# A change to a kernel

A Trainium2 kernel in Tile. Each change is traced through the code before it is run; then its result is given, and at the end why.

## The inputs

From the reference program:

~~~python
D_MODEL = 1024
BATCH = 1
SEQ = 1024
DEPTH = 2
N_MIXERS = 2
N_A_LAYERS = (DEPTH + 1) // 2
N_B_LAYERS = DEPTH // 2
DN_HEADS = 8
DN_HEAD_DIM = 128
DN_KEY = DN_HEADS * DN_HEAD_DIM
DN_VAL = DN_HEADS * DN_HEAD_DIM
DN_QKV = 2 * DN_KEY + DN_VAL
DN_IN = DN_QKV + DN_VAL + 2 * DN_HEADS
DN_CONV = 4
DN_CHUNK = 64
CF_CH = D_MODEL
CF_KERNEL = 31
FF_DIM = 4 * D_MODEL
ALPHA = (2.0 * DEPTH) ** 0.25
BETA_INIT = (8.0 * DEPTH) ** -0.25
N_MOD = 6
LN_EPS = 1e-5
RMS_EPS = 1e-6
L2_EPS = 1e-6
kernel_name = "hybrid_gdn_conformer_deepnorm_adaln"
_drawn_inputs = setup_inputs
def setup_inputs(seed: int = 0) -> dict:
    key = jax.random.key(seed)
    ks = jax.random.split(key, 24)
    nrm = jax.random.normal
    f32 = jnp.float32
    x = nrm(ks[0], (BATCH, SEQ, D_MODEL), f32)
    c = nrm(ks[1], (BATCH, D_MODEL), f32)
    ada_w = nrm(ks[2], (DEPTH, D_MODEL, N_MOD * D_MODEL), f32) * (0.1 * D_MODEL ** -0.5)
    ada_b = nrm(ks[3], (DEPTH, N_MOD * D_MODEL), f32) * 0.01
    ln_g = 1.0 + 0.01 * nrm(ks[4], (DEPTH, 2, D_MODEL), f32)
    ln_b = 0.01 * nrm(ks[5], (DEPTH, 2, D_MODEL), f32)
    dn_w_in = nrm(ks[6], (N_A_LAYERS, D_MODEL, DN_IN), f32) * D_MODEL ** -0.5
    dn_conv_w = nrm(ks[7], (N_A_LAYERS, DN_CONV, DN_QKV), f32) * DN_CONV ** -0.5
    dn_a_log = jnp.log(jax.random.uniform(ks[8], (N_A_LAYERS, DN_HEADS), f32, 1.0, 16.0))
    dt = jnp.exp(jax.random.uniform(ks[9], (N_A_LAYERS, DN_HEADS), f32, float(np.log(1e-3)), float(np.log(1e-1))))
    dn_dt_bias = dt + jnp.log(-jnp.expm1(-dt))
    dn_norm_w = 1.0 + 0.01 * nrm(ks[10], (N_A_LAYERS, DN_HEAD_DIM), f32)
    dn_w_out = nrm(ks[11], (N_A_LAYERS, DN_VAL, D_MODEL), f32) * (BETA_INIT * DN_VAL ** -0.5)
    cf_w_in = nrm(ks[12], (N_B_LAYERS, D_MODEL, 2 * CF_CH), f32) * D_MODEL ** -0.5
    cf_dw_w = nrm(ks[13], (N_B_LAYERS, CF_KERNEL, CF_CH), f32) * CF_KERNEL ** -0.5
    cf_dw_b = 0.01 * nrm(ks[14], (N_B_LAYERS, CF_CH), f32)
    cf_ln_g = 1.0 + 0.01 * nrm(ks[15], (N_B_LAYERS, CF_CH), f32)
    cf_ln_b = 0.01 * nrm(ks[16], (N_B_LAYERS, CF_CH), f32)
    cf_w_out = nrm(ks[17], (N_B_LAYERS, CF_CH, D_MODEL), f32) * (BETA_INIT * CF_CH ** -0.5)
    ff_w1 = nrm(ks[18], (DEPTH, D_MODEL, FF_DIM), f32) * D_MODEL ** -0.5
    ff_w2 = nrm(ks[19], (DEPTH, FF_DIM, D_MODEL), f32) * (BETA_INIT * FF_DIM ** -0.5)
    return {"x": x, "c": c, "ada_w": ada_w, "ada_b": ada_b, "ln_g": ln_g, "ln_b": ln_b,
            "dn_w_in": dn_w_in, "dn_conv_w": dn_conv_w, "dn_a_log": dn_a_log,
            "dn_dt_bias": dn_dt_bias, "dn_norm_w": dn_norm_w, "dn_w_out": dn_w_out,
            "cf_w_in": cf_w_in, "cf_dw_w": cf_dw_w, "cf_dw_b": cf_dw_b, "cf_ln_g": cf_ln_g,
            "cf_ln_b": cf_ln_b, "cf_w_out": cf_w_out, "ff_w1": ff_w1, "ff_w2": ff_w2}
def setup_inputs(seed=0):
    import zlib
    import numpy as np
    out = dict(_drawn_inputs(seed))
    spreads = {}
    factors = {'ada_b': 4.273,
     'ln_g': 2.77,
     'dn_norm_w': 36.327,
     'cf_dw_b': 8.0,
     'cf_ln_g': 64.0,
     'cf_ln_b': 64.0,
     'ln_b': 6.63}
    for name, (base, spread) in spreads.items():
        noise = np.random.default_rng([zlib.crc32(name.encode()), seed]).standard_normal(out[name].shape)
        drawn = base * np.exp(spread * noise) if base else spread * noise
        out[name] = __import__('jax').numpy.asarray(drawn.astype(out[name].dtype))
    for name, factor in factors.items():
        out[name] = (out[name] * factor).astype(out[name].dtype)
    return out
~~~

## The kernel

This version passes the check below. Parts that the changes do not touch are left out, as marked.

~~~python
from contextlib import ExitStack
import numpy as np
import concourse.bass as bass
import concourse.tile as tile
from concourse import mybir
from concourse._compat import with_exitstack
F32 = mybir.dt.float32
F32R = mybir.dt.float32r
AF = mybir.ActivationFunctionType
ALU = mybir.AluOpType
PSUM = bass.MemoryType.PSUM
DRAM = bass.MemoryType.DRAM
P = 128
D = 1024
S = 1024
KT = D // P
HALF = 512
NH = 8
NCH = S // P
NC2 = NCH // 2
CONV = 4
CFK = 31
FF = 4096
ALPHA = 4.0 ** 0.25
LN_EPS = 1e-5
RMS_EPS = 1e-6
L2_EPS = 1e-6
NB = 16
SKEW0 = 2
SKEW1 = 6
C_ADAB = 0
C_LNG = C_ADAB + 96
C_LNB = C_LNG + 32
C_CONV = C_LNB + 32
C_NORM = C_CONV + 96
C_DW = C_NORM + 1
C_DWB = C_DW + 8 * CFK
C_CG = C_DWB + 8
C_CB = C_CG + 8
NCOLS = C_CB + 8
K_ID = 0
K_TRI = 1
K_STR = 2
K_LOW = 3
NCONST = 4
CONSTW = NCONST * P + NB * NB + 8
_mark = lambda s: None
@with_exitstack
def tile_hybrid(ctx, tc, xT, c, adaT, cols, rows, gates, w_gate, w_first, w_dn, w_dno, w_cf, w_cfo,
                w_1, w_2, consts, out):
    nc = tc.nc
    ve, sc, te, gp = nc.vector, nc.scalar, nc.tensor, nc.gpsimd
    uid = [0]
    def nm(s):
        uid[0] += 1
        return f"{s}_{uid[0]}"
    class Bufs:
        def __init__(self, name, **tags):
            self.stack = ExitStack()
            self.pool, self.tags = self.stack.enter_context(tc.tile_pool(name=name, bufs=1)), tags
        def __call__(self, tag, n=HALF, dt=F32, p=P):
            return self.pool.tile([p, n] if isinstance(n, int) else [p] + n, dt, name=nm(tag), tag=tag,
                                  bufs=self.tags.get(tag, 1))
        def close(self):
            self.stack.close()
    cb = Bufs("const")
    hb = Bufs("act", tz=3, lo=20)
    wb = Bufs("weights", raw=3, whi=2, wlo=2)
    sm = Bufs("small", st=2, mv=2, rs=2, nb=2, ssn=2, nk=2, br2=6, eq=6, gl=6, ss=3, Rt=2, vt=2)
    dr = ctx.enter_context(tc.tile_pool(name="dr", bufs=1, space=DRAM))
    pstack = ExitStack()
    banks = {}
    def psum_phase(**tags):
        pstack.close()
        banks["pool"] = pstack.enter_context(tc.tile_pool(name=nm("psum"), bufs=1, space=PSUM))
# ... lines 76 to 82 stand in the diff
        return slice(hf * HALF, (hf + 1) * HALF)
    mod = [[cb(f"mod{l}_{j}", KT) for j in range(6)] for l in range(2)]
    condb = cb("condb", D)
    def raw_tile(ap):
        raw = wb("raw", 1024)
        nc.sync.dma_start(raw, ap)
        return raw
    def ada(l, j, k):
        raw = raw_tile(adaT[l, j * KT + k])
        ve.tensor_tensor_reduce(out=raw, in0=raw, in1=condb, op0=ALU.mult, op1=ALU.add,
                                scale=1.0, scalar=0.0, accum_out=mod[l][j][:, k:k + 1])
        a = C_ADAB + l * 48 + j * KT + k
        m = mod[l][j][:, k:k + 1]
        ve.scalar_tensor_tensor(m, m, 1.0 if j in (1, 2, 4, 5) else 0.0, col[:, a:a + 1], op0=ALU.add, op1=ALU.add)
    ada_left = [(l, j, k) for l, j in ((0, 2), (0, 3), (0, 4), (0, 5), (1, 0), (1, 1), (1, 2), (1, 3), (1, 4), (1, 5))
                for k in range(KT)]
    def ada_some(n):
        for _ in range(min(n, len(ada_left))):
            ada(*ada_left.pop(0))
    def load_w(ap):
        raw = raw_tile(ap)
        hi = wb("whi", 1024, F32R)
        sc.copy(hi, raw)
        lo = wb("wlo", 1024, F32R)
        ve.tensor_tensor(lo, raw, hi.bitcast(F32), op=ALU.subtract)
        return hi, lo
    def mm3(ps, w, off, acts, first=True, last=True):
        n = len(acts)
        for i, (ah, al) in enumerate(acts):
            s_ = slice(off + i * P, off + (i + 1) * P)
            te.matmul(ps, lhsT=w[0][:, s_], rhs=ah, start=(first and i == 0), stop=False)
            te.matmul(ps, lhsT=w[0][:, s_], rhs=al, start=False, stop=False)
            te.matmul(ps, lhsT=w[1][:, s_], rhs=ah, start=False, stop=(last and i == n - 1))
    H = [[None] * KT, [None] * KT]
    AX = [[None] * KT, [None] * KT]
    def ax_tile(k, hf):
        return hb(f"ax{k}_{hf}")
    def lo_of(lo, x32, hi):
        ve.tensor_tensor(lo, x32, hi.bitcast(F32), op=ALU.subtract)
    def put_h(k, hf, hi_op, x32):
        hi, lo = hb(f"hh{k}_{hf}", dt=F32R), hb("lo", dt=F32R)
        hi_op(hi)
        lo_of(lo, x32, hi)
        H[hf][k] = (hi, lo)
    def power(o, i, e):
# ... lines 128 to 133 stand in the diff
    col = cb("col", NCOLS)
    nc.sync.dma_start(col, cols)
    def h0(k, hf):
        t = hb("tz")
        nc.sync.dma_start(t, xT[k][:, half_of(hf)])
        s_, b_ = mod[0][1][:, k:k + 1], mod[0][0][:, k:k + 1]
# ... lines 140 to 146 stand in the diff
        h0(k, 0)
        w = load_w(w_first[k])
        for n, ps in enumerate(first):
            mm3(ps, w, n * P, [H[0][k]], k == 0, k == KT - 1)
    kcl = cb("kcl", CONSTW)
    nc.sync.dma_start(kcl, consts)
    kc = kcl[:, 0:NCONST * P].rearrange("p (n m) -> p n m", m=P)
    low16 = kc[:, K_LOW, :]
    eye = kcl[:, NCONST * P:NCONST * P + NB * NB]
    blk_mask = kcl[:, NCONST * P + NB * NB:]
    gate_c = cb("gate_c", [2, NH])
    nc.sync.dma_start(gate_c, gates.rearrange("(o a) h -> o a h", o=1).broadcast_to([P, 2, NH]))
    ident = kc[:, K_ID, :]
    ones = cb("ones", 1)
    gp.memset(ones, 1.0)
    expo = {}
    for e in (0.5, -0.5):
# ... lines 164 to 172 stand in the diff
    hist = dp("hist", [24, CONV - 1])
    gp.memset(hist, 0.0)
    states = [dp(f"S{h}", P) for h in range(NH)]
    beta, gam, negam, kdec, gdr = {}, {}, {}, {}, {}
    def v3(t):
        return t.rearrange("p (c m) -> p c m", m=P)
    def bc_col(t2d):
        return t2d.unsqueeze(2).broadcast_to(VC)
    def flat(t):
        return t.rearrange("p h c -> p (h c)")
    def token_gates(hf):
        if hf == 0:
            ps = first[0]
        else:
            gw = load_w(w_gate)
            ps = bank("pd")
# ... lines 189 to 194 stand in the diff
        gv = gps[:, 0:64].rearrange("p (c t h) -> p t h c", t=2, h=NH)
        def tile_(name):
            return dp(f"{name}{hf}", [NH, NC2])
# ... lines 198 to 217 stand in the diff
        te.matmul(ps[:, n:2 * n], lhsT=kc[:, K_STR, :], rhs=flat(gcol), start=True, stop=True)
        gm, ng, kd = [tile_(x) for x in ("gam", "negam", "kdec")]
        ve.tensor_copy(flat(gm), ps[:, 0:n])
# ... lines 221 to 226 stand in the diff
        ve.tensor_copy(grow, ps[0:n, 0:P])
# ... lines 228 to 241 stand in the diff
        if hf == 0:
            gp.tensor_copy(hist[:, nt, :], pre[:, HALF:])
        a = db(tag)
        b_ = C_CONV + nt * CONV
        sc.activation(a, ps, AF.Copy, scale=col[:, b_ + 3:b_ + 4])
        for j in range(3):
# ... lines 248 to 267 stand in the diff
        br2 = sm("br2", NC2)
        ve.reciprocal(br2, ssn[:, 0, :])
# ... lines 270 to 285 stand in the diff
            te.matmul(g[:, blk(j)], lhsT=k[:, blk(j)], rhs=k[:, blk(j)], start=True, stop=True)
# ... lines 287 to 311 stand in the diff
            t = T[:, 0:i + 1, i + 1:]
# ... lines 313 to 353 stand in the diff
                              start=True, stop=True)
# ... lines 355 to 363 stand in the diff
            ch = hf * NC2 + j
            cs = blk(j)
            if ch == 0:
                Rt = vn[:, cs]
            else:
                pp = bank("ps")
# ... lines 370 to 430 stand in the diff
    lb = Bufs("ln", tl=2)
    def ln_stats(r, tt):
        st = sm("st", [2, 6])
        pss = []
        for g in range(2):
            ps = bank("pp")
            for j in range(4):
                te.transpose(ps[:, blk(j)], r[g * 4 + j][:, blk(tt)], ident)
            ve.bn_stats(st[:, g, :], ps)
            pss.append(ps)
        mv = sm("mv", 2)
        ve.bn_aggr(mv, st)
        rs = sm("rs", 1)
        gp.tensor_scalar(rs, mv[:, 1:2], LN_EPS, None, op0=ALU.add)
        power(rs, rs, -0.5)
        nb = sm("nb", 1)
        ve.scalar_tensor_tensor(nb, mv[:, 0:1], -1.0, rs, op0=ALU.mult, op1=ALU.mult)
        return mv, rs, nb, pss
    def ln_tok(r, tt):
        _, rs, nb, pss = ln_stats(r, tt)
        xn = [hb("lo"), hb("lo")]
        for g in range(2):
            sc.activation(xn[g], pss[g], AF.Identity, bias=nb, scale=rs)
        return xn
    def ln_back(r, evac):
        xs = [ln_tok(r, tt) for tt in range(4)]
        for k in range(KT):
            ps = bank("ps")
            for tt in range(4):
                te.transpose(ps[:, blk(tt)], xs[tt][k // 4][:, blk(k % 4)], ident)
            evac(k, ps)
    def mod_cols(l, which):
        a = (l * 2 + which) * KT
        g, b = col[:, C_LNG + a:C_LNG + a + KT], col[:, C_LNB + a:C_LNB + a + KT]
        shift, scale = (mod[l][3], mod[l][4]) if which == 0 else (mod[l + 1][0], mod[l + 1][1])
        o = cb(f"lnc{l}_{which}", [4, KT])
        ve.tensor_mul(o[:, 0], g, scale)
        ve.tensor_mul(o[:, 1], b, scale)
        ve.tensor_add(o[:, 1], o[:, 1], shift)
        ve.tensor_scalar(o[:, 2], g, ALPHA, None, op0=ALU.mult)
        ve.tensor_scalar(o[:, 3], b, ALPHA, None, op0=ALU.mult)
        return o
    def ln_mod(hf, o):
        r = list(AX[hf])
        def evac(k, ps):
            sg, sb, ag, ab = [o[:, i, k:k + 1] for i in range(4)]
            h32 = lb("tl")
            ve.tensor_scalar(h32, ps, sg, sb, op0=ALU.mult, op1=ALU.add)
            put_h(k, hf, lambda hi: sc.activation(hi, ps, AF.Identity, bias=sb, scale=sg), h32)
# ... lines 480 to 492 stand in the diff
        for f in range(4):
            w = load_w(w_1[l, ci * 4 + f])
            ada_some(per)
            for hf in halves:
                ps = bank("pd")
                mm3(ps, w, 0, H[hf])
                r = hb("tz")
                sc.activation(r, ps, AF.Relu)
                s_ = mb("ts")
                hi, lo = mb("xh", dt=F32R), mb("xl", dt=F32R)
                sc.activation(hi, r, AF.Square)
                if len(halves) == 1:
                    sc.activation(s_, r, AF.Square)
                else:
                    ve.scalar_tensor_tensor(s_, ps, 0.0, r, op0=ALU.max, op1=ALU.mult)
                lo_of(lo, s_, hi)
                hid[hf].append((hi, lo))
        return hid
    def mlp_down(l, ci, hid, per=0):
        _mark(f'm{l}_dn{tuple(hid)}')
        for dp_ in range(KT // 2):
            w = load_w(w_2[l, ci, dp_])
            if dp_ % 2:
                ada_some(per)
            for j in range(2):
                for hf in hid:
                    ps = bank("pd")
                    mm3(ps, w, j * 512, hid[hf])
                    resid(ps, dp_ * 2 + j, hf, mod[l][5])
# ... lines 522 to 538 stand in the diff
    for ci in range(1, SKEW0):
        mlp(mb, 0, ci, 0, 1, per=2)
    mb.close()
    mb = Bufs("cf", xh=4, xl=4, ts=2, cv=10, u=5)
    CV = [[None] * KT, [None] * KT]
    chist = cb("chist", [KT, CFK - 1])
    gp.memset(chist, 0.0)
    def cf_in(hf, ct):
        _mark(f'cfin{hf}')
        wv, wg = load_w(w_cf[ct]), load_w(w_cf[KT + ct])
        pv, pg = bank("pd"), bank("pd")
        mm3(pv, wv, 0, H[hf])
        mm3(pg, wg, 0, H[hf])
        sg = hb("tz")
        sc.activation(sg, pg, AF.Sigmoid)
        u = mb("u", HALF + CFK - 1)
        gp.tensor_copy(u[:, 0:CFK - 1], chist[:, ct, :])
        ve.tensor_tensor(u[:, CFK - 1:], pv, sg, op=ALU.mult)
        if hf == 0:
            gp.tensor_copy(chist[:, ct, :], u[:, HALF:])
        _mark(f'conv{hf}')
        at = tc.cur_priority
        tc.cur_priority = at + 4000
        cv = mb("cv")
        b_ = C_DW + ct * CFK
        sc.activation(cv, u[:, CFK - 1:], AF.Identity, bias=col[:, C_DWB + ct:C_DWB + ct + 1],
                      scale=col[:, b_ + CFK - 1:b_ + CFK])
        for j in range(CFK - 1):
            ve.scalar_tensor_tensor(cv, u[:, j:j + HALF], col[:, b_ + j:b_ + j + 1], cv, op0=ALU.mult, op1=ALU.add)
        tc.cur_priority = at
        CV[hf][ct] = cv
    def ln_silu(hf):
        _mark(f'lncf{hf}')
        def evac(k, ps):
            s_ = lb("tl")
            sc.activation(s_, ps, AF.Silu, bias=col[:, C_CB + k:C_CB + k + 1], scale=col[:, C_CG + k:C_CG + k + 1])
            put_h(k, hf, lambda hi: sc.copy(hi, s_), s_)
        ln_back(CV[hf], evac)
    def cf_out(hf):
        _mark(f'cfo{hf}')
        out_proj(w_cfo, mod[1][2], hf)
        _mark(f'ln10_{hf}')
        ln_mod(hf, o10)
    def ln01(hf):
        _mark(f'ln01_{hf}')
        ln_mod(hf, o01)
    def pieces(l, ci, hf):
        h_ = {}
        def up():
            h_.update(mlp_up(mb, l, ci, (hf,)))
        return [up, lambda: mlp_down(l, ci, h_)]
    for ci in range(SKEW0, 8):
        mlp(mb, 0, ci, 0, per=1)
    ada_some(100)
    o01, o10 = mod_cols(0, 1), mod_cols(1, 0)
    ln01(0)
    fill = [p_ for ci in range(SKEW0, 8) for p_ in pieces(0, ci, 1)]
    for p_ in fill[:2]:
        p_()
    fill = fill[2:]
    cf_in(0, 0)
    for ct in range(1, KT):
        cf_in(0, ct)
        fill.pop(0)()
    while len(fill) > 2:
        fill.pop(0)()
    ln_silu(0)
    for p_ in fill:
        p_()
    ln01(1)
    cf_out(0)
    fill = [p_ for ci in range(SKEW1) for p_ in pieces(1, ci, 0)]
    for ct in range(4):
        cf_in(1, ct)
    for ct in range(4, KT):
        fill.pop(0)()
        cf_in(1, ct)
    while len(fill) > 3:
        fill.pop(0)()
    ln_silu(1)
    fill.pop(0)()
    cf_out(1)
    fill.pop(0)()
    fill.pop(0)()
# ... lines 623 to 625 left out
    mb = Bufs("mlp1", xh=8, xl=8, ts=2)
# ... lines 627 to 630 left out
    for i in range(2):
        for g in range(2):
            nc.sync.dma_start(rw[i][g], rows[i:i + 1, half_of(g)].broadcast_to([P, HALF]))
    def ln_last(hf, tt):
        _mark(f'fin{hf}')
        mv, rs, nb, pss = ln_stats(AX[hf], tt)
        t0 = (hf * 4 + tt) * P
        xn = [hb("lo"), hb("lo")]
        ve.scalar_tensor_tensor(xn[0], pss[0], mv[:, 0:1], rw[0][0], op0=ALU.subtract, op1=ALU.mult)
        sc.activation(xn[1], pss[1], AF.Identity, bias=nb, scale=rs)
        ve.scalar_tensor_tensor(xn[0], xn[0], rs, rw[1][0], op0=ALU.mult, op1=ALU.add)
        gp.tensor_tensor(xn[1], xn[1], rw[0][1], op=ALU.mult)
        gp.tensor_tensor(xn[1], xn[1], rw[1][1], op=ALU.add)
        for g in range(2):
            nc.sync.dma_start(out[t0:t0 + P, half_of(g)], xn[g])
# ... lines 646 to 648 left out
    for q in range(2):
        qs = slice(q * 256, (q + 1) * 256)
        _mark('m1_last')
        for dp_ in range(KT // 2):
            w = load_w(w_2[1, 7, dp_])
            for j in range(2):
                ps = bank("pd")
                k = dp_ * 2 + j
                mm3(ps[:, 0:256], w, j * 512, [(a[:, qs], b[:, qs]) for a, b in hid[1]])
                ve.scalar_tensor_tensor(AX[1][k][:, qs], ps[:, 0:256], mod[1][5][:, k:k + 1], AX[1][k][:, qs],
                                        op0=ALU.mult, op1=ALU.add)
# ... lines 660 to 664 left out
    for b in (sm, wb, hb, cb):
# ... lines 666 to 669 left out
def _cols(v):
    return v.reshape(-1, P).T
def _consts():
    i = np.arange(P)
    r, c_ = i[:, None], i[None, :]
    m = [r == c_, r <= c_, r > c_, ((r // NB) % 2 == 1) & (c_ // NB == r // NB - 1),
         np.broadcast_to(np.eye(NB).reshape(1, -1), (P, NB * NB)), r // NB == np.arange(8)[None, :]]
    return np.concatenate([a.astype(np.float32) for a in m], axis=1)
def layout(x, c, ada_w, ada_b, ln_g, ln_b, dn_w_in, dn_conv_w, dn_a_log, dn_dt_bias,
           dn_norm_w, dn_w_out, cf_w_in, cf_dw_w, cf_dw_b, cf_ln_g, cf_ln_b, cf_w_out, ff_w1, ff_w2):
    cols = np.concatenate([
# ... lines 681 to 683 left out
        cf_dw_w[0].reshape(CFK, KT, P).transpose(2, 1, 0).reshape(P, KT * CFK),
# ... lines 685 to 687 left out
    return {
        "xT": x[0].T.reshape(KT, P, S),
# ... lines 690 to 693 left out
        "gates": np.stack([dn_a_log[0], dn_dt_bias[0]]),
        "w_gate": _wtiles(wg)[0],
        "w_first": np.concatenate([wg] + [dn_w_in[0][:, n * P:(n + 1) * P] for n in (8, 0, 16, 9, 1, 17, 10)],
                                  axis=1).reshape(KT, P, 1024),
        "w_dn": _wtiles(dn_w_in[0][:, :4096]),
        "w_dno": _wtiles(dn_w_out[0]),
# ... lines 700 to 705 left out
def kernel(**inputs):
# ... lines 707 to 711 left out
    for name, a in layout(**{k: np.asarray(v) for k, v in inputs.items()}).items():
        a = np.ascontiguousarray(a)
        arrays[f"in_{name}_dram"] = a
        args.append(nc.dram_tensor(f"in_{name}_dram", a.shape, mybir.dt.from_np(a.dtype), kind="ExternalInput").ap())
    args.append(nc.dram_tensor("out_0_dram", (S, D), F32, kind="ExternalOutput").ap())
# ... lines 717 to 720 left out
~~~

## The check

Each version is built for the chip and then run in the instruction-level simulator with its race detector on. The run must end, and the outputs must be finite and agree with the reference within bounds. A version can fail by a data race, a semaphore race, a deadlock, NaN or inf, wrong values, a read of memory that it has not written, or a refusal by the build. The simulator fills memory that was never written with NaN and refuses most reads of bytes that still belong to an earlier tile. Tile gives a tile its slot at its first write; tiles of one tag take their slots in the order in which the code first writes them, while other ready work may be reordered; a deadlock over slots is found when the kernel is built.

## Change 1, to the kernel above

~~~diff
--- before.py
+++ after.py
@@ -76,7 +76,7 @@
         banks.update(tags)
     def bank(tag):
         return banks["pool"].tile([P, HALF], F32, name=nm(tag), tag=tag, bufs=banks[tag])
-    psum_phase(pd=2, pp=2, pi0=1, pi1=1, ps=2)
+    psum_phase(pd=2, pp=2, pi=2, ps=2)
     def blk(j):
         return slice(j * P, (j + 1) * P)
     def half_of(hf):
@@ -128,6 +128,26 @@
         gp.tensor_tensor(o, i, expo[e][:, 0:i.shape[1]], op=ALU.pow)
     def resid(ps, k, hf, g):
         ve.scalar_tensor_tensor(AX[hf][k], ps, g[:, k:k + 1], AX[hf][k], op0=ALU.mult, op1=ALU.add)
+    def x_again(k, hf):
+        AX[hf][k] = ax_tile(k, hf)
+        nc.sync.dma_start(AX[hf][k], xT[k][:, half_of(hf)])
+        gp.tensor_scalar(AX[hf][k], AX[hf][k], ALPHA, None, op0=ALU.mult)
+    def out_tile(w_dram, g, k, hf, per=0):
+        w = load_w(w_dram[k])
+        ada_some(per)
+        ps = bank("pd")
+        for j in range(KT):
+            mm3(ps, w, j * P, [H[hf][j]], j == 0, j == KT - 1)
+            if j < KT - 1:
+                yield
+        resid(ps, k, hf, g)
+        yield
+    def run(g):
+        for _ in g:
+            pass
+    def out_proj(w_dram, g, hf, per=0):
+        for k in range(KT):
+            run(out_tile(w_dram, g, k, hf, per))
     _mark('ada0')
     nc.sync.dma_start(condb, c.broadcast_to([P, D]))
     sc.activation(condb, condb, AF.Silu)
@@ -140,7 +160,7 @@
         x32 = hb("tz")
         sc.activation(x32, t, AF.Identity, bias=b_, scale=s_)
         put_h(k, hf, lambda hi: sc.activation(hi, t, AF.Identity, bias=b_, scale=s_), x32)
-    first = [bank(t) for t in ("pd", "pd", "pp", "pp", "pi0", "pi1", "ps")]
+    first = [bank(t) for t in ("pd", "pd", "pp", "pp", "pi", "pi", "ps")]
     for k in range(KT):
         ada(0, 0, k)
         ada(0, 1, k)
@@ -164,9 +184,11 @@
         expo[e] = cb(nm("expo"), NC2)
         gp.memset(expo[e], e)
     dp = Bufs("dnp")
-    db = Bufs("dn", pre=2, k=4, q=4, v=2, NT=2, VT=2, W=2, A=2, X=2, T=1, Xc=2)
+    db = Bufs("dn", pre=2, k=4, q=4, v=2, NT=2, A=2, Xc=2, o=2, gb=2)
     VC = [P, NC2, P]
     GS = [P, NH, NC2]
+    future = dp("future", P)
+    ve.tensor_scalar(future, kc[:, K_TRI, :], -1.0, 1.0e30, op0=ALU.add, op1=ALU.mult)
     nea = dp("nea", NH)
     sc.activation(nea, gate_c[:, 0, :], AF.Exp)
     ve.tensor_scalar(nea, nea, -1.0, None, op0=ALU.mult)
@@ -189,6 +211,8 @@
             mm3(ps, gw, 0, H[hf])
         gt = hb("tz")
         sc.copy(gt[0:16, :], ps[0:16, :])
+        if hf:
+            yield
         gps = bank("pp")
         for j in range(NC2):
             te.transpose(gps[:, j * 16:(j + 1) * 16], gt[0:16, blk(j)], ident[0:16, 0:16])
@@ -198,20 +222,21 @@
         b_, gx, gy, gz, gq, gcol = [tile_(n) for n in ("beta", "gx", "gy", "gz", "gq", "gcol")]
         sc.activation(b_, gv[:, 0], AF.Sigmoid)
         ve.tensor_tensor(gx, gv[:, 1], gate_c[:, 1, :].unsqueeze(2).broadcast_to(GS), op=ALU.add)
-        ve.tensor_scalar(gy, gx, -1.0, None, op0=ALU.mult)
-        ve.tensor_tensor(gy, gx, gy, op=ALU.min)
-        sc.activation(gy, gy, AF.Exp)
-        ve.tensor_scalar(gz, gy, 2.0, None, op0=ALU.add)
+        sc.activation(gy, gx, AF.Abs)
+        sc.activation(gy, gy, AF.Exp, scale=-1.0)
+        gp.tensor_scalar(gz, gy, 2.0, None, op0=ALU.add)
         ve.reciprocal(gz, gz)
-        ve.tensor_mul(gy, gy, gz)
-        ve.tensor_mul(gz, gy, gy)
-        ve.tensor_scalar(gq, gz, 2.0 / 19.0, 2.0 / 17.0, op0=ALU.mult, op1=ALU.add)
+        gp.tensor_mul(gy, gy, gz)
+        gp.tensor_mul(gz, gy, gy)
+        gp.tensor_scalar(gq, gz, 2.0 / 19.0, 2.0 / 17.0, op0=ALU.mult, op1=ALU.add)
         for t_ in range(15, 0, -2):
-            ve.tensor_mul(gq, gq, gz)
-            ve.tensor_scalar(gq, gq, 2.0 / t_, None, op0=ALU.add)
-        ve.tensor_mul(gq, gq, gy)
-        ve.scalar_tensor_tensor(gq, gx, 0.0, gq, op0=ALU.max, op1=ALU.add)
-        ve.tensor_tensor(gcol, gq, nea.unsqueeze(2).broadcast_to(GS), op=ALU.mult)
+            gp.tensor_mul(gq, gq, gz)
+            gp.tensor_scalar(gq, gq, 2.0 / t_, None, op0=ALU.add)
+        gp.tensor_mul(gq, gq, gy)
+        gp.tensor_scalar(gx, gx, 0.0, None, op0=ALU.max)
+        gp.tensor_add(gq, gq, gx)
+        gp.tensor_tensor(gcol, gq, nea.unsqueeze(2).broadcast_to(GS), op=ALU.mult)
+        yield
         n = NH * NC2
         ps = bank("pp")
         te.matmul(ps[:, 0:n], lhsT=kc[:, K_TRI, :], rhs=flat(gcol), start=True, stop=True)
@@ -221,6 +246,7 @@
         sc.activation(flat(kd), ps[:, n:2 * n], AF.Exp)
         sc.activation(ng, gm, AF.Exp)
         ve.tensor_scalar(ng, ng, -1.0, None, op0=ALU.mult)
+        yield
         ps = bank("pp")
         te.transpose(ps[0:n, 0:P], flat(gm), ident)
         grow = dp("grow", P, p=n)
@@ -228,14 +254,18 @@
         d = dr.tile([NH, HALF], F32, name=nm("gdr"))
         nc.sync.dma_start(d.rearrange("h (c p) -> (h c) p", p=P), grow)
         beta[hf], gam[hf], negam[hf], kdec[hf], gdr[hf] = b_, gm, ng, kd, d
-    def conv_tile(nt, hf, tag):
+        yield
+    def proj_tile(nt, hf, tag, out):
         i = 1 + 3 * (nt % 8) + (1, 0, 2)[nt // 8]
         if hf == 0 and i < len(first):
             ps = first[i]
         else:
             w = load_w(w_dn[nt])
             ps = bank("pd")
-            mm3(ps, w, 0, H[hf])
+            for j in range(KT):
+                mm3(ps, w, j * P, [H[hf][j]], j == 0, j == KT - 1)
+                if j < KT - 1:
+                    yield
         pre = db("pre", HALF + CONV - 1)
         gp.tensor_copy(pre[:, 0:CONV - 1], hist[:, nt, :])
         sc.copy(pre[:, CONV - 1:], ps)
@@ -248,20 +278,50 @@
             ve.scalar_tensor_tensor(a, pre[:, j:j + HALF], col[:, b_ + j:b_ + j + 1], a,
                                     op0=ALU.mult, op1=ALU.add)
         sc.activation(a, a, AF.Silu)
-        return a
-    def head_prep(h, hf, k, q, v):
-        kd = hb(f"ax{6 + h % 2}_{1 - hf}")
+        out[tag] = a
+        yield
+    def z_tile(h, hf):
+        w = load_w(w_dn[24 + h])
+        ada_some(1)
+        ps = bank("pd")
+        for j in range(KT):
+            mm3(ps, w, j * P, [H[hf][j]], j == 0, j == KT - 1)
+            if j < KT - 1:
+                yield
+        AX[hf][h] = ax_tile(h, hf)
+        sc.activation(AX[hf][h], ps, AF.Silu)
+        yield
+    def temp(kind, u):
+        i = {"V": u % 2, "kd": 2 + u % 3, "E": 5 + u % 3}[kind]
+        return hb(f"ax{i}_{1 if u < 10 else 0}")
+    def head_gb(u, d):
+        hf, h = divmod(u, NH)
+        d["gb"] = db("gb")
+        nc.sync.dma_start(d["gb"], gdr[hf][h:h + 1, :].broadcast_to([P, HALF]))
+    def head_prep(u, d):
+        hf, h = divmod(u, NH)
+        k, q, v, gb = d["k"], d["q"], d["v"], d["gb"]
+        E = temp("E", u)
+        for j in range(NC2):
+            ve.scalar_tensor_tensor(E[:, blk(j)], gb[:, blk(j)], gam[hf][:, h, j:j + 1], future,
+                                    op0=ALU.subtract, op1=ALU.min)
+        sc.activation(E, E, AF.Exp)
+        sc.activation(gb, gb, AF.Exp)
+        gl = sm("gl", NC2)
+        gp.tensor_copy(gl, v3(gb)[:, :, P - 1])
+        kd = temp("kd", u)
         ssn = sm("ssn", [2, NC2])
-        sq = db("sq")
         for i, t in enumerate((k, q)):
             ps = bank("pp")
             for j in range(NC2):
                 te.transpose(ps[:, blk(j)], t[:, blk(j)], ident)
-            for j in range(NC2):
-                sc.activation(sq[:, blk(j)], ps[:, blk(j)], AF.Square, accum_out=ssn[:, i, j:j + 1])
             if i == 0:
                 for j in range(NC2):
                     sc.activation(kd[:, blk(j)], ps[:, blk(j)], AF.Copy, scale=kdec[hf][:, h, j:j + 1])
+            for j in range(NC2):
+                sc.activation(ps[:, blk(j)], ps[:, blk(j)], AF.Square, accum_out=ssn[:, i, j:j + 1])
+            if i == 0:
+                yield
         gp.tensor_scalar(flat(ssn), flat(ssn), L2_EPS, None, op0=ALU.add)
         nk = sm("nk", NC2)
         power(nk, ssn[:, 0, :], 0.5)
@@ -270,16 +330,7 @@
         ve.tensor_mul(br2, br2, beta[hf][:, h, :])
         eq = sm("eq", NC2)
         ve.tensor_scalar(eq, ssn[:, 1, :], RMS_EPS * P, None, op0=ALU.mult)
-        gb = db("gb")
-        nc.sync.dma_start(gb, gdr[hf][h:h + 1, :].broadcast_to([P, HALF]))
-        E = hb(f"ax{h % 3}_{1 - hf}")
-        ve.tensor_tensor(v3(E), v3(gb), bc_col(gam[hf][:, h, :]), op=ALU.subtract)
-        gp.affine_select(v3(E), v3(E), pattern=[[0, NC2], [1, P]], compare_op=ALU.is_ge, fill=-1.0e30,
-                         base=0, channel_multiplier=-1)
-        sc.activation(E, E, AF.Exp)
-        sc.activation(gb, gb, AF.Exp)
-        gl = sm("gl", NC2)
-        gp.tensor_copy(gl, v3(gb)[:, :, P - 1])
+        yield
         NT = db("NT")
         g = bank("pp")
         for j in range(NC2):
@@ -287,25 +338,31 @@
         for j in range(NC2):
             ve.scalar_tensor_tensor(NT[:, blk(j)], g[:, blk(j)], br2[:, j:j + 1], E[:, blk(j)],
                                     op0=ALU.mult, op1=ALU.mult)
+        d["NT"] = NT
+        head_diag(u, d)
+        yield
+        vn = hb("lo")
+        ps = bank("pp")
+        for j in range(NC2):
+            te.transpose(ps[:, blk(j)], v[:, blk(j)], ident)
+        ve.tensor_tensor(v3(vn), v3(ps), bc_col(nk), op=ALU.mult)
+        yield
         g = bank("pp")
         for j in range(NC2):
             te.matmul(g[:, blk(j)], lhsT=k[:, blk(j)], rhs=q[:, blk(j)], start=True, stop=True)
         ve.tensor_tensor(E, g, E, op=ALU.mult)
         ve.tensor_tensor(q, q, gb, op=ALU.mult)
-        vn = hb("lo")
-        ps = bank("pp")
-        for j in range(NC2):
-            te.transpose(ps[:, blk(j)], v[:, blk(j)], ident)
-        ve.tensor_tensor(v3(vn), v3(ps), bc_col(nk), op=ALU.mult)
-        return br2, eq, gl, E, kd, vn, NT
-    def head_inv(h, hf, NT):
-        pi = f"pi{h % 2}"
+        d.update(br2=br2, eq=eq, gl=gl, E=E, kd=kd, vn=vn)
+        yield
+    def head_diag(u, d):
         d_in = dr.tile([P, HALF], F32, name=nm("d_in"), tag="d_in", bufs=2)
-        nc.sync.dma_start(d_in, NT)
-        A, X, T = db("A", [NB, NB], p=32), db("X", [NB, NB], p=32), db("T", [NB, NB], p=32)
+        nc.sync.dma_start(d_in, d["NT"])
+        d["A"] = db("A", [NB, NB], p=32)
         for ch in range(NC2):
             diag = bass.AP(d_in.tensor, d_in.offset + ch * P, [[NB * HALF + NB, 8], [HALF, NB], [1, NB]])
-            nc.sync.dma_start(A[ch * 8:(ch + 1) * 8], diag)
+            nc.sync.dma_start(d["A"][ch * 8:(ch + 1) * 8], diag)
+    def head_sub(u, d):
+        A, X, T = d["A"], db("X", [NB, NB], p=32), db("T", [NB, NB], p=32)
         gp.tensor_copy(X, eye[0:32].rearrange("p (a b) -> p a b", a=NB))
         for i in range(NB - 1):
             sh = [32, i + 1, NB - 1 - i]
@@ -313,41 +370,54 @@
             ve.tensor_tensor(t, X[:, 0:i + 1, i:i + 1].broadcast_to(sh), A[:, i:i + 1, i + 1:].broadcast_to(sh),
                              op=ALU.mult)
             ve.tensor_tensor(X[:, 0:i + 1, i + 1:], X[:, 0:i + 1, i + 1:], t, op=ALU.subtract)
+            if i % 3 == 2 and i < NB - 2:
+                yield
         d_out = dr.tile([32, NB * NB], F32, name=nm("d_out"), tag="d_out", bufs=2)
         nc.sync.dma_start(d_out, X.rearrange("p a b -> p (a b)"))
         Xc = db("Xc", [NC2, NB])
         nc.sync.dma_start(Xc, bass.AP(d_out.tensor, d_out.offset, [[NB, P], [8 * NB * NB, NC2], [1, NB]]))
-        V, VT, W = hb(f"ax{3 + h % 3}_{1 - hf}"), db("VT"), db("W")
+        d["Xc"] = Xc
+        yield
+    def head_inv(u, d):
+        NT = d["NT"]
+        V, VT, W = temp("V", u), db("VT"), db("W")
+        d["V"] = V
         sh = [P, NC2, 8, NB]
-        ve.tensor_tensor(V.rearrange("p (c j b) -> p c j b", c=NC2, j=8), Xc.unsqueeze(2).broadcast_to(sh),
+        ve.tensor_tensor(V.rearrange("p (c j b) -> p c j b", c=NC2, j=8), d["Xc"].unsqueeze(2).broadcast_to(sh),
                          blk_mask.unsqueeze(1).unsqueeze(3).broadcast_to(sh), op=ALU.mult)
         def transposed(n):
-            ps = bank(pi)
+            ps = bank("pi")
             for j in range(NC2):
                 te.transpose(ps[0:n, j * n:(j + 1) * n], V[0:n, j * P:j * P + n], ident[0:n, 0:n])
             sc.copy(VT[0:n].rearrange("p (c m) -> p c m", c=NC2)[:, :, 0:n],
                     ps[0:n, 0:NC2 * n].rearrange("p (c m) -> p c m", c=NC2))
         def at(t, j, r, c, n):
             return t[r:r + n, j * P + c:j * P + c + n]
+        yield
         transposed(P)
-        ps = bank(pi)
+        yield
+        ps = bank("pi")
         for j in range(NC2):
             te.matmul(ps[:, blk(j)], lhsT=NT[:, blk(j)], rhs=VT[:, blk(j)], start=True, stop=True)
         ve.tensor_tensor(v3(W), v3(ps), low16.unsqueeze(1).broadcast_to(VC), op=ALU.mult)
-        ps = bank(pi)
+        yield
+        ps = bank("pi")
         for j in range(NC2):
             te.matmul(ps[:, blk(j)], lhsT=W[:, blk(j)], rhs=V[:, blk(j)], start=True, stop=True)
         ve.tensor_tensor(V, V, ps, op=ALU.subtract)
+        yield
         for b_, n in ((32, P), (64, 64)):
             transposed(n)
-            w = bank(pi)
+            yield
+            w = bank("pi")
             for j in range(NC2):
                 for r in range(0, P, 2 * b_):
                     te.matmul(at(w, j, r + b_, r, b_), lhsT=at(NT, j, r, r + b_, b_), rhs=at(VT, j, r, r, b_),
                               start=True, stop=True)
             for r in range(0, P, 2 * b_):
                 sc.copy(v3(W)[r + b_:r + 2 * b_, :, r:r + b_], v3(w)[r + b_:r + 2 * b_, :, r:r + b_])
-            x = bank(pi)
+            yield
+            x = bank("pi")
             for j in range(NC2):
                 for r in range(0, P, 2 * b_):
                     te.matmul(at(x, j, r, r + b_, b_), lhsT=at(W, j, r + b_, r, b_), rhs=at(V, j, r + b_, r + b_, b_),
@@ -355,9 +425,11 @@
             for r in range(0, P, 2 * b_):
                 sc.activation(v3(V)[r:r + b_, :, r + b_:r + 2 * b_], v3(x)[r:r + b_, :, r + b_:r + 2 * b_], AF.Copy,
                               scale=-1.0)
-        return V
-    def head_scan(h, hf, k, q, V, br2, eq, gl, E, kd, vn):
-        o_tok = db("o")
+            yield
+    def head_scan(u, d):
+        hf, h = divmod(u, NH)
+        k, q, V, E, kd, vn = [d[n] for n in ("k", "q", "V", "E", "kd", "vn")]
+        d["o"] = o_tok = db("o")
         ss = sm("ss", NC2)
         St = states[h]
         for j in range(NC2):
@@ -370,61 +442,132 @@
                 te.matmul(pp[:, 0:P], lhsT=k[:, cs], rhs=St, start=True, stop=True)
                 Rt = sm("Rt", P)
                 ve.scalar_tensor_tensor(Rt, pp[:, 0:P], negam[hf][:, h, j:j + 1], vn[:, cs], op0=ALU.mult, op1=ALU.add)
+            yield
             pu = bank("ps")
             te.matmul(pu[:, 0:P], lhsT=V[:, cs], rhs=Rt, start=True, stop=True)
             vt = sm("vt", P)
-            ve.tensor_scalar(vt, pu[:, 0:P], br2[:, j:j + 1], None, op0=ALU.mult)
+            ve.tensor_scalar(vt, pu[:, 0:P], d["br2"][:, j:j + 1], None, op0=ALU.mult)
+            yield
             po = bank("ps")
+            if ch < NCH - 1:
+                pS = bank("ps")
+                te.matmul(pS[:, 0:P], lhsT=kd[:, cs], rhs=vt, start=True, stop=True)
             if ch:
                 te.matmul(po[:, 0:P], lhsT=q[:, cs], rhs=St, start=True, stop=False)
             te.matmul(po[:, 0:P], lhsT=E[:, cs], rhs=vt, start=(ch == 0), stop=True)
             if ch < NCH - 1:
-                pS = bank("ps")
-                te.matmul(pS[:, 0:P], lhsT=kd[:, cs], rhs=vt, start=True, stop=True)
                 if ch == 0:
                     ve.tensor_copy(St, pS[:, 0:P])
                 else:
-                    ve.scalar_tensor_tensor(St, St, gl[:, j:j + 1], pS[:, 0:P], op0=ALU.mult, op1=ALU.add)
+                    ve.scalar_tensor_tensor(St, St, d["gl"][:, j:j + 1], pS[:, 0:P], op0=ALU.mult, op1=ALU.add)
             sc.copy(o_tok[:, cs], po[:, 0:P])
             sc.activation(po[:, 0:P], po[:, 0:P], AF.Square, accum_out=ss[:, j:j + 1])
-        ve.scalar_tensor_tensor(ss, ss, 1.0 / P, eq, op0=ALU.mult, op1=ALU.add)
-        power(ss, ss, -0.5)
-        ve.tensor_tensor(v3(o_tok), v3(o_tok), bc_col(ss), op=ALU.mult)
+            if j == NC2 - 1:
+                ve.scalar_tensor_tensor(ss, ss, 1.0 / P, d["eq"], op0=ALU.mult, op1=ALU.add)
+                power(ss, ss, -0.5)
+                ve.tensor_tensor(v3(o_tok), v3(o_tok), bc_col(ss), op=ALU.mult)
+            yield
+    def head_out(u, d):
+        hf, h = divmod(u, NH)
         ps = bank("ps")
         for j in range(NC2):
-            te.transpose(ps[:, blk(j)], o_tok[:, blk(j)], ident)
-        AX[hf][h] = ax_tile(h, hf)
-        sc.copy(AX[hf][h], ps)
-    def head(h, hf):
-        _mark(f'proj{hf}{h}')
-        k, q, v = conv_tile(8 + h, hf, "k"), conv_tile(h, hf, "q"), conv_tile(16 + h, hf, "v")
-        _mark(f'prep{hf}{h}')
-        br2, eq, gl, E, kd, vn, NT = head_prep(h, hf, k, q, v)
-        _mark(f'inv{hf}{h}')
-        V = head_inv(h, hf, NT)
-        _mark(f'scan{hf}{h}')
-        head_scan(h, hf, k, q, V, br2, eq, gl, E, kd, vn)
-    def out_gate(hf):
-        for h in range(NH):
-            w = load_w(w_dn[24 + h])
-            ada_some(1)
-            ps = bank("pd")
-            mm3(ps, w, 0, H[hf])
-            z = hb("tz")
-            sc.activation(z, ps, AF.Silu)
-            ve.scalar_tensor_tensor(AX[hf][h], z, col[:, C_NORM:C_NORM + 1], AX[hf][h], op0=ALU.mult, op1=ALU.mult)
-        for h in range(NH):
-            put_h(h, hf, lambda hi: sc.copy(hi, AX[hf][h]), AX[hf][h])
-    for hf in range(2):
-        _mark(f'gates{hf}')
-        token_gates(hf)
-        for h in range(NH):
-            head(h, hf)
-            if hf == 0:
-                _mark('h0B')
-                h0(h, 1)
-        _mark(f'z{hf}')
-        out_gate(hf)
+            te.transpose(ps[:, blk(j)], d["o"][:, blk(j)], ident)
+        ve.scalar_tensor_tensor(AX[hf][h], ps, col[:, C_NORM:C_NORM + 1], AX[hf][h], op0=ALU.mult, op1=ALU.mult)
+        yield
+    def slot(dense, *streams):
+        at = []
+        n = sum(c_ for _, c_, _ in dense)
+        i = 0
+        for lab, c_, g in dense:
+            for _ in range(c_):
+                at.append(((i + 0.5) / n, 1, len(at), lab, g))
+                i += 1
+        for lab, c_, a, b, g in streams:
+            for j in range(c_):
+                at.append((a + (b - a) * (j + 0.5) / c_, 0, len(at), lab, g))
+        for _, _, _, lab, g in sorted(at, key=lambda e: e[:3]):
+            _mark(lab)
+            next(g, None)
+    heads = [{} for _ in range(2 * NH)]
+    def tile_of(u, tag):
+        hf, h = divmod(u, NH)
+        return (f"proj{hf}{h}", KT, proj_tile({"q": 0, "k": 8, "v": 16}[tag] + h, hf, tag, heads[u]))
+    def gate_of(i):
+        hf, h = divmod(i, NH)
+        return (f"z{hf}", KT, z_tile(h, hf))
+    order = [(u, t_) for u in range(2 * NH) for t_ in "kqv"]
+    order[6:12] = [(2, "k"), (2, "q"), (3, "k"), (3, "q"), (2, "v"), (3, "v")]
+    done = 7
+    with tc.manual_schedule(engines={mybir.EngineType.PE}):
+        gates = token_gates(0)
+        next(gates)
+        for u, t_ in order[:done]:
+            _mark(f"proj0{u}")
+            run(tile_of(u, t_)[2])
+        plan = {0: (3, 0), 1: (1, 2), 2: (1, 2), 3: (0, 3), 4: (3, 1)}
+        plan.update({t_: (3, 0) for t_ in range(5, 12)})
+        plan.update({t_: (3, 1) for t_ in range(12, 16)})
+        plan.update({16: (0, 2), 17: (0, 2), 18: (0, 0)})
+        dno0 = {17: (3,), 18: (6, 0, 4)}
+        zs = 0
+        for t_ in range(19):
+            np_, nz = plan[t_]
+            for k in dno0.get(t_, ()):
+                x_again(k, 0)
+            dense = [gate_of(zs + i) for i in range(nz)] + [tile_of(*o_) for o_ in order[done:done + np_]]
+            dense += [("dno0", KT, out_tile(w_dno, mod[0][2], k, 0, 1)) for k in dno0.get(t_, ())]
+            done, zs = done + np_, zs + nz
+            st = []
+            if t_ == 0:
+                st.append(("gates0", 2, 0.9, 1.0, gates))
+            if t_ == 8:
+                st.append(("gates1", 3, 0.0, 1.5, gates))
+            u = t_ - 4
+            if 0 <= u:
+                st.append((f"scan{u // 8}{u % 8}", 1, 0.6, 0.7, head_out(u, heads[u])))
+            u = t_ - 3
+            if 0 <= u < 16:
+                st.append((f"scan{u // 8}{u % 8}", 12, 0.0, 1.0, head_scan(u, heads[u])))
+            u = t_ - 2
+            if 0 <= u < 16:
+                st.append((f"inv{u // 8}{u % 8}", 10, 0.0, 1.0, head_inv(u, heads[u])))
+            u = t_ - 1
+            if 0 <= u < 16:
+                st.append((f"prep{u // 8}{u % 8}", 5, 0.0, 0.4, head_prep(u, heads[u])))
+                st.append((f"inv{u // 8}{u % 8}", 5, 0.4, 0.9, head_sub(u, heads[u])))
+            _mark('h0B')
+            for k in {1: [0], 2: [1], 3: [2, 3], 4: [4], 5: [5], 6: [6], 7: [7]}.get(t_, []):
+                h0(k, 1)
+            slot(dense, *st)
+            if t_ == 7:
+                gates = token_gates(1)
+                _mark("gates1")
+                next(gates)
+            if t_ < 16:
+                head_gb(t_, heads[t_])
+            if t_ in (8, 9, 10):
+                for k in (range(5), (5,), (6,))[t_ - 8]:
+                    _mark('og')
+                    put_h(k, 0, lambda hi: sc.copy(hi, AX[0][k]), AX[0][k])
+            if t_ == 11:
+                _mark('og')
+                put_h(7, 0, lambda hi: sc.copy(hi, AX[0][7]), AX[0][7])
+            if t_ >= 17:
+                for k in (range(5), (5,))[t_ - 17]:
+                    _mark('og')
+                    put_h(k, 1, lambda hi: sc.copy(hi, AX[1][k]), AX[1][k])
+        for k in (7, 1, 2, 5):
+            x_again(k, 0)
+        _mark('dno0')
+        run(out_tile(w_dno, mod[0][2], 7, 0, 1))
+        _mark('scan17')
+        run(head_out(15, heads[15]))
+        _mark('og')
+        for k in (6, 7):
+            put_h(k, 1, lambda hi: sc.copy(hi, AX[1][k]), AX[1][k])
+        _mark('dno0')
+        for k in (1, 2, 5):
+            run(out_tile(w_dno, mod[0][2], k, 0, 1))
     db.close()
     dp.close()
     psum_phase(pd=4, pp=2, ps=2)
@@ -480,13 +623,6 @@
             AX[hf][k] = ax_tile(k, hf)
             sc.activation(AX[hf][k], ps, AF.Identity, bias=ab, scale=ag)
         ln_back(r, evac)
-    def out_proj(w_dram, g, hf, per=0):
-        for k in range(KT):
-            w = load_w(w_dram[k])
-            ada_some(per)
-            ps = bank("pd")
-            mm3(ps, w, 0, H[hf])
-            resid(ps, k, hf, g)
     def mlp_up(mb, l, ci, halves, per=0):
         _mark(f'm{l}_up{halves}')
         hid = {hf: [] for hf in halves}
@@ -522,17 +658,15 @@
     def mlp(mb, l, ci, *halves, per=0):
         mlp_down(l, ci, mlp_up(mb, l, ci, halves, per), per)
     _mark('dno0')
-    for hf in range(2):
-        for k in range(KT):
-            AX[hf][k] = ax_tile(k, hf)
-            nc.sync.dma_start(AX[hf][k], xT[k][:, half_of(hf)])
-            gp.tensor_scalar(AX[hf][k], AX[hf][k], ALPHA, None, op0=ALU.mult)
-        _mark(f'dno{hf}')
-        out_proj(w_dno, mod[0][2], hf, 1)
-        if hf == 0:
-            o00 = mod_cols(0, 0)
-        _mark(f'ln00_{hf}')
-        ln_mod(hf, o00)
+    o00 = mod_cols(0, 0)
+    for k in range(KT):
+        x_again(k, 1)
+    _mark('ln00_0')
+    ln_mod(0, o00)
+    _mark('dno1')
+    out_proj(w_dno, mod[0][2], 1)
+    _mark('ln00_1')
+    ln_mod(1, o00)
     mb = Bufs("mlp0", xh=8, xl=8, ts=2)
     mlp(mb, 0, 0, 0, per=1)
     mlp(mb, 0, 0, 1, per=1)
~~~

### Trace

1. The hunks, in order.
- `psum_phase`: `pi0`, `pi1` merge into `pi=2`; eight banks as before. `first` takes two `pi` tiles.
- `x_again`, generator `out_tile`, `out_proj` move up: tags `ax{k}_{hf}`, `pd`.
- `db` tags change: `VT`, `W` fall to 1 slot, `gb=2`, `o=2`; new tile `future`.
- `token_gates` gains yields; softplus moves to GpSimd and `AF.Abs`.
- `proj_tile`, `z_tile`, `temp`, `head_gb`, `head_prep`: mask by `min` with `future`, Square in place in PSUM.
- `head_sub`, `head_inv`, `head_scan`, `head_out` become generators; `pS` precedes `po`.
- `slot` interleaves them over 19 slots under `tc.manual_schedule` on PE.
- The tail: `x_again(k, 1)`, `ln_mod(0)`, `out_proj` of half 1.

2. The mask. `K_TRI` is `r <= c_`, so `future` is 0 where c ≥ r and -1e30 elsewhere. The old select kept c − r ≥ 0. `gb − gam` is a sum of non-positive `gcol` for c ≥ r, so `min` with 0 leaves it; elsewhere Exp(-1e30) is 0. Softplus: exp(-|gx|) equals exp(min(gx, −gx)). The GpSimd operands `gz, gy, gq, gx, nea` are all SBUF. The `kd` copy now precedes the in-place Square on the same ScalarE queue, and Tile tracks that write-after-read.

3. Generator counts. `slot` calls `next` c times. `proj_tile`, `z_tile`, `out_tile`: 7+1 = 8 yields, c = 8. `head_prep`: 5. `head_sub`: i = 2, 5, 8, 11 (14 fails `i < NB - 2`) plus one, 5. `head_inv`: 4 + 2×3 = 10. `head_scan`: 3×4 = 12. All match.

`token_gates(0)` yields after `gcol`, after `ng`, and at the end: 1 + 2 = 3. `token_gates(1)` has 4 = 1 + 3. Its positions are 1.5×(0.5, 1.5, 2.5)/3 = 0.25, 0.75, 1.25, all inside slot 8, so `gdr[1]` exists when `head_gb(8)` runs after it.

4. Projection order. `done` starts at 7: heads 0, 1 and k2, with i = 1..6 from `first` and k2 at i = 7. `len(first)` is 7 by the printed list, while `w_first` carries eight blocks and the loop is `enumerate(first)`; so i = 7 loads `w_dn[10]`, which is correct either way. Slot 0: q2, k3, q3. Slot 1: v2. Slot 2: v3. Slot 4: head 4; slot t = 5..15: head t. Total 7+3+1+1+3+33 = 48. Prep u runs in slot u+1, after its three tiles. z tiles: half 0 in slots 1–4 (2+2+3+1 = 8), all before the first overwrite of `H[0]` at the end of slot 8; half 1 in slots 12–17 (4+2+2 = 8). `h0(7, 1)` is emitted at slot 7, before k8 in slot 8.

5. Tags k, q (4 slots). k_u lives from slot u to scan in slot u+3. Before slot 0, k0..k2 exist; k3 comes in slot 0; k4 in slot 4 after scan 0 in slot 3. In steady state k_u needs k_{u−4}, freed in slot u−1. q follows the same count. v (2): v2 in slot 1 is written at the eighth of the last dense steps (23.5/24), after prep 0 reads v0 at 0.28. v3 likewise after prep 1.

6. Borrowed `ax` tags. V uses 0–1, kd 2–4, E 5–7; suffix 1 for u < 10. E_u, kd_u live slots u+1..u+3, rotation of 3: E_{u+3} is written in slot u+4. V_u lives u+2..u+3; V_{u+2} in slot u+4. Suffix 1 is last used by u = 9 (scan in slot 12: `ax1_1`, `ax2_1`, `ax5_1`); z tiles take `ax0_1` in slot 12 (V8 freed in slot 11), `ax1_1` in 13, `ax2_1` in 14. Suffix 0: u = 10 takes E `ax6_0`, kd `ax3_0` in slot 11, and `put_h(6,0)` ran at the end of slot 10, since `head_out(6)` is in slot 10. u = 11 takes `ax7_0`, `ax4_0` in slot 12, after `put_h(7,0)` at the end of 11. `put_h(5,0)` at slot 9 follows `head_out(5)` in slot 9; 0..4 at slot 8 follow `head_out(4)`.

7. `x_again` in half 0. Slot 17: `ax3_0`, last kd13, scan 13 in slot 16. Slot 18: `ax6_0` (E13), `ax0_0` (V14, slot 17), `ax4_0` (kd14, slot 17). After the loop: 7 (E14), 1 (V15), 2 (kd15), 5 (E15), all freed by slot 18. `out_tile` reads `H[0]`, complete since slot 11.

8. `put_h(k, 1)` overwrites `hh{k}_1`. z7 of half 1 is in slot 17; the puts 0..4 come after slot 17. `head_out(u)` runs in slot u+4: h = 4 is u = 12, slot 16; h = 5 slot 17; h = 6 slot 18; h = 7 after the loop. Each put follows its head. `AX[1][h]` exists first: z5 in slot 16, z6, z7 in 17; z0 in slot 12 is dense step 7.5/32 = 0.23, `head_out(8)` at 0.65. In slot 4, z7 is unrelated to head 0.

9. Tag `lo`, 20 slots, shared by `H` lows and `vn`. vn_u lives u+1..u+3, three at once. Slot 7: 8 + 8 + vn4, vn5, vn6 = 19. vn_u is made at 0.28 of slot u+1 while vn_{u−1} and vn_{u−2} live: three. End of slot 8: old `H[0]` lows are dead (last reader, head 7 tiles in slot 7), new five plus 8 plus vn6, vn7 = 15. Slots 11–17: 16 + 3 = 19. End of 17: old half 1 dead. `ln_mod(0)`: 8 `xn` plus `H[1]` 8, with `H[0]` dead, then up to new lows as `xn` free: four spare slots take k = 0..3, after which the four g = 0 tiles free. It fits within 20.

10. PSUM across yields. `pd`: dense generators run one after another, one open bank. `token_gates(1)` evacuates `ps` to `gt` before its yield; `gt` holds one of three `tz` slots until 0.25 of slot 8, where no `h0` runs. `pp`, `pi`, `ps` are each evacuated inside the step that fills them; `po` and `pS` take both `ps` slots in one step. `pS` is first written, then `po`; its `St` read precedes the `St` update in code. At start `first[6]` holds one `ps` and is consumed before slot 0. `gps` needs `pp`, held by `first[2]`, `first[3]` until `order[:7]`, which is emitted after `next(gates)`: the PE transposes wait for the `pp` slot, freed by ScalarE copies in `proj_tile`. `first` is allocated outside the manual block, and its readers `sc.copy(pre…)` and `sc.activation(a, ps, …)` need no PE work and no gate result. ScalarE is not in `engines={PE}`, so they may pass the Sigmoid. `first[2]` (q0) needs only fresh `pre` and q slots; `first[3]` (v0) needs a v slot and the `pre` slot that k0 gives back.

11. Remaining tags. `gb` (2): gb_u written at end of slot u, dead after prep u in slot u+1. `NT` (2): prep u to inv in slot u+2; NT_{u+2} in u+3. `o` (2): scan u to `head_out` one slot later. `br2, eq, gl` have 6. `mod[0][2]`: z tiles of half 0 pop its 8 entries by slot 4; `mod[0][3]`, `[4]` need 16 more: 8 z plus 8 `out_tile`, exactly 24 before `mod_cols(0, 0)`. `hist` half 0 precedes half 1. The body of `manual_schedule` is not printed.

12. Weighing. No slot cycle, stale read or wrong operand appears in the printed lines. The riskiest access is the reuse of `ax6_0` as E10 in slot 11, closed by `(range(5), (5,), (6,))[t_ - 8]` at the end of slot 10; next is the `pp` wait in step 10. The version should pass.

Verdict before the run: it passes the check (chance of passing: 62 in 100).

### Result

The version read memory that it had not written, or went out of bounds.

~~~text
RuntimeError: Attempt to read data for sbuf tensor mod0_5_7_77 (id: 11) accessed memory that's uninitialized
~~~

## Trying a fix

The tensor is `mod[0][5]`: `mod0_5` is its tag, and 7 is the `nm` count after one `psum` name and five earlier `mod` tiles. Its columns are filled by entries 25 to 32 of `ada_left`. The kernel before popped 16 in the gate loops and 16 in two `out_proj` calls, 32 in all. The change pops 16 in `z_tile` and 8 in half 0's `out_tile`, but calls `out_proj(w_dno, mod[0][2], 1)` with `per=0`: 24. The first `mlp_up` adds columns 0 to 3, and `mlp_down` adds column 4 at `dp_` 1. At `dp_` 2, `resid` reads columns 4 and 5, and column 5 is unwritten. Eight pops must precede the MLP; half 1's `out_proj` is where they stood. Layer 1's columns are covered by `ada_some(100)`.

~~~diff
--- before.py
+++ after.py
@@ -665,5 +665,5 @@
     ln_mod(0, o00)
     _mark('dno1')
-    out_proj(w_dno, mod[0][2], 1)
+    out_proj(w_dno, mod[0][2], 1, 1)
     _mark('ln00_1')
     ln_mod(1, o00)
~~~

Eight tiles at one pop each bring the count to 32, so all eight columns of `mod[0][5]` are written in code before the first `resid` of the MLP. `mod_cols(0, 0)` still follows pop 24. The added loads share the three `raw` slots, each freed by its own reduce, so no slot cycle is expected. The failed run stopped in the MLP, so a race or wrong values could still be hidden behind it; the index arithmetic of the scan looks right. Chance of passing: 88 in 100.

The patched version passed the check.

The pass confirms that the eight missing pops were the only fault the check found; the patched version was not run on a chip. The added argument cures the fault: the columns are now computed before they are read. The interleaved schedule and the rest of the change stay. It gives up only a half-1 projection loop free of `ada` work. The sentence "Eight pops must precede the MLP" asks for too much. By the count, two more pops before the MLP would do: column 5 is then written before `dp_` 2, and columns 6 and 7 before the `resid` of `dp_` 3. Passing `per=2` in the first `mlp` call would also write all eight columns before `mlp_down`. Neither was run.

## Why change 1 failed

The rule comes from the code: `ada_some(n)` pops `ada_left` in list order, and a column exists only after its pop. After only 24 pops, the MLP's own pops come too late for columns 5 to 7 of `mod[0][5]`. The kernel above did not rely on them for these columns, since all 32 pops came first. What protected the reads there was `out_proj(w_dno, mod[0][2], hf, 1)` running for both halves.

A chip would be harmed too: three feature tiles of half 0 would take stale SBUF bytes as their gate (not run).

The trace in hindsight. Step 11 counted pops and stopped one consumer early: "8 z plus 8 `out_tile`, exactly 24 before `mod_cols(0, 0)`". That count is right, but it covers only `mod[0][2]`, `[3]` and `[4]`, and the next entry of `ada_left` was not followed to its reader. Step 1 listed "`out_proj` of half 1" without noting that the removed line ended in `hf, 1)`, while the new call passes `1` as the half and no `per`.

Everything needed was printed: the default `per=0`, the call `mlp(mb, 0, 0, 0, per=1)`, the pops in `mlp_up` and `mlp_down`, and the read of `mod[l][5]`. Step 12's weighing therefore missed a read of unwritten columns that the printed lines show.

In step 9, "Slots 11–17: 16 + 3 = 19" is exact only for slots 12 to 16: slot 11 has 7 + 8 lows and three `vn`, and slot 17 has 16 lows and two `vn`, so each holds 18. The bound of 20 still holds, and so do the yield counts of step 3.

To carry over. When a change moves or rewrites calls that pop a shared work list such as `ada_left`, total the pops before and after, watching for arguments that fall back to a default. A lower total is not a fault in itself: check every reader of the listed tiles, column by column, until the list has caught up.
